# A change to a kernel

A Trainium2 kernel in raw Bass. Each change is traced through the code before it is run; then its result is given, and at the end why.

## The inputs

From the reference program:

~~~python
D_MODEL = 2048
BATCH = 1
SEQ = 256
DEPTH = 1
POOL_WIDTH = 1024
POOL_GROUPS = 4
POOL_WINDOWS = (2, 4, 8, 16)
POOL_GROUP_DIM = POOL_WIDTH // POOL_GROUPS
CONF_WIDTH = 1024
CONF_KERNEL = 31
SCONV_WIDTH = 1024
SCONV_KERNEL = 3
N_BRANCH = 3
OFF_POOL = POOL_WIDTH
OFF_CONF = OFF_POOL + 2 * CONF_WIDTH
OFF_SCONV = OFF_CONF + 3 * SCONV_WIDTH
D_IN = OFF_SCONV + N_BRANCH * D_MODEL
D_FF = 5504
FFN_KERNEL = 3
EPS = 1e-6
DEPTH_2 = 2
GRID_W = 64
CTX_LEN = 256
HD = 64
H_A = 8
D_A = H_A * HD
H_B = 12
HKV_B = 4
D_B = H_B * HD
KV_B = HKV_B * HD
H_C = 6
NOPE_C = 128
ROPE_DIM = 64
QK_C = NOPE_C + ROPE_DIM
V_C = 128
D_C = H_C * V_C
Q_LORA = 768
KV_LORA = 512
D_MIX = D_A + D_B + D_C
N_IN = 3 * D_A + D_B + 2 * KV_B + Q_LORA + KV_LORA + ROPE_DIM + D_MIX
NA_ROWS = 8
NA_COLS = 16
SW_WINDOW = 128
SW_BLOCK = 128
Q_BLOCK = 128
ROPE_BASE = 10000.0
ADA_SCALE = 0.5
NEG_INF = -1e30
_drawn_inputs = setup_inputs
def setup_inputs(seed=0):
    out = dict(first_inputs(seed))
    for name, value in second_inputs(seed + 1).items():
        if name != "x":
            out[name + "_2"] = value
    return out
def setup_inputs(seed=0):
    import zlib
    import numpy as np
    out = dict(_drawn_inputs(seed))
    spreads = {}
    factors = {'gate_b': 8.0,
     'pool_scale': 2.673,
     'conf_conv_b': 4.894,
     'conf_ln_g': 3.374,
     'conf_ln_b': 8.0,
     'ctx_2': 3.242,
     'norm_w_2': 8.0,
     'b_ada_2': 8.0,
     'qn_a_2': 8.0,
     'kn_a_2': 8.0,
     'rpb_a_2': 8.0,
     'qn_b_2': 8.0,
     'kn_b_2': 8.0,
     'sink_b_2': 8.0,
     'qa_norm_2': 8.0,
     'kva_norm_2': 8.0,
     'w_qb_2': 4.386,
     'qn_c_2': 8.0,
     'kn_c_2': 8.0}
    for name, (base, spread) in spreads.items():
        noise = np.random.default_rng([zlib.crc32(name.encode()), seed]).standard_normal(out[name].shape)
        drawn = base * np.exp(spread * noise) if base else spread * noise
        out[name] = __import__('jax').numpy.asarray(drawn.astype(out[name].dtype))
    for name, factor in factors.items():
        out[name] = (out[name] * factor).astype(out[name].dtype)
    return out
~~~

## The kernel

This version passes the check below. Parts that the changes do not touch are left out, as marked.

~~~python
from contextlib import ExitStack
import numpy as np
import concourse.bass as bass
from concourse import mybir
F32 = mybir.dt.float32
F32R = mybir.dt.float32r
ALU = mybir.AluOpType
ACT = mybir.ActivationFunctionType
AX_X = mybir.AxisListType.X
P = 128
D = 2048
S = 256
# ... lines 13 to 16 left out
QW = 8 * P
# ... lines 18 to 52 left out
def weave(quarters, mods, before=0, lags=(0, 1, 2)):
# ... lines 54 to 82 left out
ROW_WEAVE = {name: weave([2] * len(m), m) for name, m in ROW_MODS.items()}
# ... lines 84 to 147 left out
        elif name in ("z0", "z1"):
            l = int(name[1])
            own = {pos for e in Z_WEAVE[l] for pos, _ in e["pre"] + e["mods"]}
        elif name in ROW_WEAVE or name in ("c1", "out0"):
# ... lines 152 to 185 left out
def repeat(eng, count, body, peel=0):
# ... lines 187 to 198 left out
def build(nc, stream, xT, ctxT, params, consts, natten, out):
    c_dram = nc.dram_tensor("c_dram", (2, P * KD), F32, kind="Internal").ap()
    resid = nc.dram_tensor("resid_dram", (P, KD * 2 * S), F32, kind="Internal").ap()
    KIB = 1024
    at = {}
    top = [(nc.sbuf_base + 31) // 32 * 32]
    def region(name, size):
        at[name] = top[0]
# ... lines 207 to 226 left out
    X = sb("X", [KD, 2 * S], F32, "x")
# ... lines 228 to 231 left out
    qkv = sb("qkv", [12, 2 * S], F32, "q")
# ... lines 233 to 269 left out
    sq = sb("sq", [4, 2 * S], F32, "work", 0)
# ... lines 271 to 284 left out
    csq = sb("csq", [4, 2 * S], F32, "q", 12 * KIB)
# ... lines 286 to 292 left out
    with ExitStack() as ctx:
        psum = ctx.enter_context(nc.psum_tensor("psum", [P, 8, 512], F32))
        def sem(name):
            return ctx.enter_context(nc.semaphore(name))
# ... lines 297 to 300 left out
        psum_free = sem("psum_free")
# ... lines 302 to 313 left out
        h1_hi = sem("h1_hi")
        h1_lo = sem("h1_lo")
        gate_scaled = sem("gate_scaled")
        ctx_in = sem("ctx_in")
        vector_stage = sem("vector_stage")
# ... lines 319 to 324 stand in the diff
        cat_tmp = sem("cat_tmp")
        cat_hi = sem("cat_hi")
        cat_lo = sem("cat_lo")
        sig_ready = sem("sig_ready")
        sig_used = sem("sig_used")
# ... lines 330 to 396 left out
        jobs = []
        src_no = cat_no = pair_no = 0
        def job(name, srcs, n, width, scale=(), cat=(), after=None, roped=False, eps=EPS, at_=None, pairs=None):
            nonlocal src_no, cat_no, pair_no
            jobs.append(dict(name=name, srcs=srcs, n=n, width=width, scale=scale, cat=cat, after=after,
                             roped=roped, no=len(jobs), src0=src_no, cat0=cat_no, eps=eps, at=at_, pairs=pairs,
                             pair0=pair_no))
            src_no += len(srcs)
            cat_no += len(cat)
            pair_no += KD // 2 if pairs else 0
        def whole(ap):
            return (ap, ones, 0, P)
# ... lines 409 to 411 left out
        def split_no(j):
            return sum(jobs[i]["name"] in SPLIT for i in range(j))
        JOBS_OF = {}
        def group(name, fill):
            a = len(jobs)
            fill()
            JOBS_OF[name] = range(a, len(jobs))
        def rst_of(j, p0=0, p1=P):
            w = jobs[j]["width"]
            if jobs[j]["at"]:
                return jobs[j]["at"][1][p0:p1]
            return cq_rst[p0:p1, 0:w] if jobs[j]["name"] == "cq" else rst[p0:p1, j % 2, 0:w]
        def sum_of(j):
            if jobs[j]["at"]:
                c = jobs[j]["at"][0]
                return psum[:, 7, c:c + S]
            return psum[:, 4 + j % 2, 0:jobs[j]["width"]]
        def by_token(j):
            return jobs[j]["name"] == "hx1"
        hx1_factor = stat[:, 20:22]
        def running(name, acc, c, dst, pairs=None, eps=EPS):
            job(name, [whole(acc)], D, S, eps=eps, at_=(c, dst), pairs=pairs)
        group("norm1", lambda: job("norm1", [whole(X[:, k, 0:S]) for k in range(KD)], D, S))
        group("ln", lambda: job("ln", [whole(ln_sum[:, 1, :])], BR, S, at_=(0, rst[:, 1, 0:S])))
        group("norm2", lambda: running("norm2", racc[:, 0, 0:S], 0, rst[:, 0, 0:S]))
        group("hc0", lambda: running("hc0", racc[:, 0, S:2 * S], S, rst[:, 0, S:2 * S], (0, 1)))
        group("hx0", lambda: running("hx0", racc[:, 1, 0:S], 0, rst[:, 1, 0:S], (0, 0), EPS * EPS))
        group("final", lambda: running("final", racc[:, 1, S:2 * S], S, fin_rst[:, :]))
# ... lines 440 to 445 stand in the diff
                group("hc1", lambda: running("hc1", racc[:, 0, S:2 * S], S, fin_rst[:, :], (1, 1)))
            def heads(base, count, pname, width, roped):
                for k in range(count):
                    ap = qkv[:, base + k, 0:width]
                    job(pname, [(ap, halves, 0, P)], HD, width, scale=[(ap, pv(pname, l), 0, P)], roped=roped)
            def ga():
                heads(0, 4, "qn_a", chunks_w(l), False)
                heads(4, 4, "kn_a", 2 * S, False)
            group(f"a{l}", ga)
            def gb():
                heads(0, 6, "qn_b", chunks_w(l), True)
                heads(6, 2, "kn_b", 2 * S, True)
# ... lines 458 to 464 stand in the diff
            group(f"ckv{l}", lambda: lora("ckv", 6, 4, "kva_norm", ckvcat, 0))
            group(f"cq{l}", lambda: lora("cq", 0, 6, "qa_norm", hcat, 10))
        for l in range(LAYERS):
            layer_jobs(l)
        ropes, ROPES_OF = [], {}
        for l in range(LAYERS):
            for name, targets in ((f"b{l}", [qkv[:, k, 0:S] for k in range(8)]),
                                  (f"kpe{l}", [cqk[:, KR, 0:S]]),
# ... lines 473 to 476 left out
        for l in range(LAYERS):
            for name, src, base, count in ((f"a{l}", qkv, 8, 4), (f"b{l}", qkv, 8, 2), (f"c{l}", qkv, 0, 6)):
                VTS_OF[name] = range(len(vts), len(vts) + count)
                vts += [(src[:, base + k, :], k * P) for k in range(count)]
        def projections(name, l):
            w = chunks_w(l)
            tiles_, items = [], {}
            def at_(u, *item):
                items.setdefault(u, []).append(item)
            def heads_at(js, tile0):
                for n, j in enumerate(js):
                    t = tile0 + n
                    lag = 3 if l and name == "a" else 2
                    at_(t + lag, "sum", j, 0, 1)
                    at_(t + lag, "fin", j)
                    if jobs[j]["roped"]:
                        at_(t + 3, "rope", ROPES_OF[f"{name}{l}"][n])
                    at_(t + 1, "sq", j, 0, 1, t)
                    at_(t + 1, "sqlo", j)
            if name in "ab":
                nt = 12 if name == "a" else 10
                nq_, nv_ = (4, 4) if name == "a" else (6, 2)
                for t in range(nt):
                    at = ROW_WEAVE["a0"][t]["pos"] if name + str(l) == "a0" else 2 * t
                    tiles_.append((Q0[f"{name}{l}"] + at, 2, 8, hcat, 0, w if t < nq_ else 2 * S, qkv, t))
                heads_at(JOBS_OF[f"{name}{l}"], 0)
                for n, v in enumerate(VTS_OF[f"{name}{l}"]):
                    at_(nt - nv_ + n + 2, "vt", v, nt - nv_ + n)
            else:
                for t in range(11):
                    tiles_.append((Q0[f"c{l}"] + (C1_WEAVE if l else ROW_WEAVE["c0"])[t]["pos"], 2, 8, hcat, 0, 2 * S if t < 5 else w, qkv, t + 6 if t < 5 else t - 5))
                for t in range(12):
                    tiles_.append((Q0[f"kvb{l}"] + t, 1, 4, ckvcat, 0, 2 * S, cqk if t < 6 else qkv, KN + t if t < 6 else t - 6))
                for t in range(9):
# ... lines 511 to 525 stand in the diff
                for m in range(7):
                    at_(k0 + 3 + m, "cat", cq, m)
                n0 = CSQS * l
                at_(k0, "csq", n0)
                at_(k0 + 2, "col", n0)
                for h in range(H_C):
                    at_(k0 + 1 + h, "csq", n0 + 1 + h)
                    at_(k0 + 2 + h, "col", n0 + 1 + h)
                for g in range(3):
                    at_(k0 + 3 + 2 * g, "kfin", g)
                    at_(k0 + 4 + 2 * g, "spread", g)
                for n, v in enumerate(VTS_OF[f"c{l}"]):
                    at_(q0_ + n, "vt", v, v0 + n)
                for i in range(9):
                    at_(q0_ + i + 1, "csq", n0 + 7 + i)
                    at_(q0_ + i + 2, "col", n0 + 7 + i)
                    if i % 3 == 0:
# ... lines 543 to 549 stand in the diff
            return tiles_, [items.get(u, []) for u in range(steps)]
        CSQS = 16
        csqs = []
        for l in range(LAYERS):
            w_ = chunks_w(l)
            csqs.append(dict(l=l, src=qkv[:, 10, :], sel=halves[:, 0:1], col=24, width=2 * S, group=0, tile=4, psum=False))
            for h in range(H_C):
                csqs.append(dict(l=l, src=cqk[:, KN + h, :], sel=ones[:, 0:1], col=4 * (h % 2), width=2 * S, group=h // 2,
                                 tile=11 + h, psum=False))
            for i in range(9):
                t, m = i // 3, i % 3
                if m == 0:
                    csqs.append(dict(l=l, src=psum[:, BANK[T0[f"qb{l}"] + i], 0:w_], sel=halves[:, 0::HD],
                                     col=40, width=w_, group=3 + t, tile=23 + i, psum=True))
                else:
                    csqs.append(dict(l=l, src=cqk[:, 2 * t + m - 1, 0:w_], sel=ones[:, 0:1], col=32 + 4 * (m - 1), width=w_,
# ... lines 566 to 570 left out
        Y_PLACE = KD - Y_EARLY
        tiles_of_c = [projections("c", l)[0] for l in range(LAYERS)]
        def copied(first, t):
            return first + t + 1 + BANKS
        pairs, PAIRS_OF = [], {}
        biases = []
        def pair_of(l, kind, c, qt):
            q0 = P * qt
            ctx_q = qt >= 2
            k0, nk = (S, S) if ctx_q else (0, 2 * S)
            u = dict(no=len(pairs), kind=kind, c=c, nk=nk, k0=k0, q0=q0, bias=None, swa=None, sink=None,
                     scale=(QK_C if kind == "c" else HD) ** -0.5)
            halves_ = [slice(HD * a, HD * a + HD) for a in range(2)]
            if kind == "a":
                u.update(qk=[[(qkv[r, c, q0:q0 + P], qkv[r, 4 + c, k0:k0 + nk]) for r in halves_]], v=[P * c, P * c + HD],
# ... lines 586 to 589 left out
            elif kind == "b":
                t = c // 3
                u.update(qk=[[(qkv[r, c, q0:q0 + P], qkv[r, 6 + t, k0:k0 + nk]) for r in halves_]], v=[P * t, P * t + HD],
# ... lines 593 to 596 left out
            else:
                u.update(qk=[[(cqk[:, 2 * c + a, q0:q0 + P], cqk[:, KN + 2 * c + a, k0:k0 + nk]) for a in range(2)],
                             [(cqk[r, QROPE + c, q0:q0 + P], cqk[r, KR + c, k0:k0 + nk]) for r in halves_]],
# ... lines 600 to 611 left out
        def beside(kind, l):
            n, slots = len(PAIRS_OF[f"{kind}{l}"]), 4 * Z_SPLIT[l]["ab".index(kind) + 1]
            at = {2 + -(-p * (slots - 3) // (n + 1)): p for p in range(n + 2)}
            assert len(at) == n + 2 and max(at) < slots
            z0 = sum(Z_SPLIT[l][:"ab".index(kind) + 1])
            for s, p in at.items():
                assert p < 2 or pairs[PAIRS_OF[f"{kind}{l}"][p - 2]]["c"] + (0 if kind == "a" else 4) < z0 + (s - 2) // 4
            return at
        PIECE = {"pooled": 0, "sconv": 8, "acc": 16, "ffn": 32}
# ... lines 621 to 631 left out
        def _(sp):
# ... lines 633 to 654 left out
            def load(n0, i):
                for k in range(SLOTS):
                    n = n0 + SLOTS * i + k
                    sp.wait_ge(weights_used, n + 1)
                    src = stream[n] if isinstance(n, int) else \
                        stream[bass.ds(n, 1)].rearrange("a p c -> p (a c)")
                    sp.dma_start(raw[:, k, :], src).then_inc(raw_in[k], 16)
# ... lines 662 to 681 left out
        def _(act):
# ... lines 683 to 696 left out
            def squares(j, a, b):
                J = jobs[j]
                if J["name"] in SPLIT:
                    n, i = J["src0"], 2 * (split_no(j) % 2)
                    act.wait_ge(sq_used, n - (j > 0 and jobs[j - 1]["name"] in SPLIT))
                    act.activation(sq[:, i, 0:J["width"]], J["srcs"][0][0], ACT.Square)
                    act.drain()
                    act.activation(sq_hi[:, i + 1, 0:J["width"]], sq[:, i, 0:J["width"]], ACT.Copy).then_inc(sq_split, 1)
                    return
                for m in range(a, b):
                    ap, _, p0, p1 = J["srcs"][m]
                    n = J["src0"] + m
                    if n >= 4:
# ... lines 710 to 715 stand in the diff
                act.activation(r, r, ACT.Sqrt).then_inc(sqrt_ready, 1)
            def cat_hi_part(J, m):
                _, parts, cat, k = J["cat"][m]
                n = J["cat0"] + m
                act.wait_ge(cat_tmp, n + 1)
                for a, b, _, shift in parts:
                    if shift is None:
                        last = act.activation(cat[:, k, a:b], tmp[:, n % 2, a:b], ACT.Copy)
                    else:
                        last = act.activation(cat[:, k, a:b], tmp[:, n % 2, a:b], ACT.Identity, bias=shift)
                last.then_inc(cat_hi, 1)
            def run_job(j):
                J = jobs[j]
                if J["after"]:
                    act.wait_ge(vector_stage, STAGE[J["after"]])
                squares(j, 0, len(J["srcs"]))
                root(j)
                for m in range(len(J["cat"])):
                    cat_hi_part(J, m)
            def piece(n, nb, cat, k, c0):
                act.wait_ge(piece_ready, n + nb + 1)
                act.activation(pick(cat, k, c0, c0 + S), tmp[:, n % 2, 0:S], ACT.Copy).then_inc(piece_hi, 1)
            def of_tile(func, dst, bank, s, d, no, nb, bias=0.0, width=S, scale=1.0, c0=0, done=sig_ready):
                act.wait_ge(weights_used, s + d + SLOTS + 1)
                act.wait_ge(sig_used, no + nb + 1)
                act.activation(dst[:, no % 2, 0:width], psum[:, bank, c0:c0 + width], func, bias=bias,
                               scale=scale).then_inc(done, 1)
            def square(no, ring, d, srcs, scales):
                for m, (ap, scale) in enumerate(zip(srcs, scales)):
                    last = act.activation(rsq[:, ring, S * m:S * m + S], ap(), ACT.Square, scale=scale)
                last.then_inc(rsq_ready, 1)
            def pair(j, m):
                l, c = jobs[j]["pairs"]
                n = jobs[j]["pair0"] + m
# ... lines 750 to 794 left out
            for k in range(16):
                hi(C0["pool"] + k + AHEAD)
                if k % 2 == 1:
# ... lines 798 to 803 left out
                    act.drain().then_inc(psum_free, 1)
# ... lines 805 to 870 left out
            def y_hi(l, g):
# ... lines 872 to 875 left out
                at = (a + Y_PLACE) % KD
                act.activation(hcat[:, at:at + b - a, 0:chunks_w(l)], X[:, a:b, 0:chunks_w(l)], ACT.Copy).then_inc(ycat_hi, 1)
# ... lines 878 to 893 left out
            def ffn(weave_, c0, cb, n, g=0, at_=None, wide=None):
                for t, e in enumerate(weave_):
                    if wide is not None and 0 < t <= 2 * n:
                        ts = T0["ffn"] + 32 * wide + t - 1
                        act.wait_ge(weights_used, SQ[c0 + weave_[t - 1]["cpos"] + 1] + SLOTS + 1)
                        act.wait_ge(psum_free, BANKS + ts - 1)
# ... lines 900 to 907 left out
                    elif 0 < t <= 2 * n:
# ... lines 909 to 948 left out
            def projected(name, l):
                tiles_, items = projections(name, l)
                first = T0[f"{name}{l}"]
                for u, (s, nq) in enumerate(t[0:2] for t in tiles_):
                    hi(SQ.index(s) + AHEAD)
                    if name == "a" and l:
                        for m in [m for some in A1_PAIRS[u:u + 1] for m in some if m < KD // 2]:
                            pair(JOBS_OF["hc1"][0], m)
                    for_heads(items[u], first, l)
                    if nq == 2:
# ... lines 959 to 965 stand in the diff
                        n, C = it[1], csqs[it[1]]
                        if n == CSQS * l:
                            ckv = jobs[JOBS_OF[f"ckv{l}"][0]]
                            act.wait_ge(cat_lo, ckv["cat0"] + len(ckv["cat"]))
                        if C["psum"]:
                            act.wait_ge(weights_used, tiles_of_c[l][C["tile"]][0] + SLOTS + 1)
                        else:
                            act.wait_ge(psum_free, copied(first, C["tile"]))
                        if n >= 4:
                            act.wait_ge(csq_used, n - 3)
                        act.activation(csq[:, n % 4, 0:C["width"]], C["src"], ACT.Square).then_inc(csq_ready, 1)
                    elif it[0] in ("kfin", "qfin"):
                        col_root(l, it[1] + (3 if it[0] == "qfin" else 0))
                    elif it[0] == "vt":
# ... lines 980 to 982 left out
                                       psum[:, 7, :].rearrange("p (t c) -> p t c", t=4),
                                       ACT.Copy).then_inc(vt_used, 1)
                    elif it[0] == "cat" and it[2] < len(jobs[it[1]]["cat"]):
                        cat_hi_part(jobs[it[1]], it[2])
# ... lines 987 to 992 stand in the diff
                act.wait_ge(max_ready, no + 1)
                if no >= 2:
                    act.wait_ge(t_ready, no - 1)
                for h in range(2):
# ... lines 997 to 1012 left out
            def gate(l, z):
                name, t = Z_TILE[l][z]
                of_tile(ACT.Tanh, tmp, BANK[T0[name] + t], SQ[C0[name] + 2 * t + 1], 0, SIG[f"z{l}"] + z, 0,
                        width=chunks_w(l), scale=0.5)
            def z_beside(kind, l, carry):
                name, us = f"z{kind}{l}", PAIRS_OF[f"{kind}{l}"]
                at = beside(kind, l)
                z0 = sum(Z_SPLIT[l][:"ab".index(kind) + 1])
                n = Z_SPLIT[l]["ab".index(kind) + 1]
                for s in range(4 * n):
                    p = at[s] if s in at else len(us) + 1
# ... lines 1024 to 1034 left out
            for l in range(LAYERS):
# ... lines 1036 to 1052 left out
                for t, todo in enumerate(Z_CONV[l]):
                    for c in todo:
# ... lines 1055 to 1085 left out
        def _(vec):
# ... lines 1087 to 1103 left out
            def cat_lo_part(J, m):
                ap, parts, cat, k = J["cat"][m]
# ... lines 1106 to 1114 left out
            def deviation(j):
                J = jobs[j]
                r, s = (hx1_factor, psum[:, 6, 0:2]) if by_token(j) else (rst_of(j), sum_of(j))
                vec.wait_ge(sq_used, J["src0"] + len(J["srcs"]))
# ... lines 1119 to 1131 left out
            def cat_chunk(j, m):
                J = jobs[j]
                if m < len(J["cat"]):
                    ap, parts, cat, k = J["cat"][m]
# ... lines 1136 to 1173 left out
            vec.sem_inc(psum_free, BANKS)
# ... lines 1175 to 1192 left out
            def conf(i):
                for k in range(8):
# ... lines 1195 to 1206 left out
                    elif k % 4 == 1:
                        tile_done(s, d)
                        vec.tensor_tensor(half[:, 1, :], ps, rst_of(norm1), ALU.mult).then_inc(psum_free, 1)
                    else:
                        tile_done(s, d)
                        vec.tensor_tensor(half[:, 0, :], ps, rst_of(norm1), ALU.mult).then_inc(psum_free, 1)
# ... lines 1213 to 1239 left out
            for k in range(16):
                lo(C0["pool"] + k + AHEAD)
                if k % 2 == 1:
# ... lines 1243 to 1248 left out
                    shift, m, src = 1, 0, u
                    while shift < POOL_WINDOWS[t // 2]:
# ... lines 1251 to 1253 left out
                        shift, src = 2 * shift, upad[:, m, :]
# ... lines 1255 to 1262 left out
            def sconv(i):
                for k in range(24):
# ... lines 1265 to 1272 left out
                    if k % 6 == 3:
# ... lines 1274 to 1276 left out
                        vec.tensor_tensor(half[:, 0, :], psum[:, bank, 0:S], sig[:, no % 2, :],
                                          ALU.mult).then_inc(psum_free, 2)
# ... lines 1279 to 1285 left out
                    if k % 6 == 5:
# ... lines 1287 to 1289 left out
                        vec.tensor_tensor(tmp[:, n % 2, 0:S], psum[:, bank, 0:S], half[:, 1, :],
                                          ALU.mult).then_inc(psum_free, 1)
# ... lines 1292 to 1296 left out
            for k in range(2):
                lo(C0["mix"] + k + AHEAD)
                for m in range(4):
                    t = 4 * k + m
                    vec.wait_ge(mixed_hi, t + 1)
                    vec.scalar_tensor_tensor(hcat[:, KB + t, 3 * S:4 * S], psum[:, BANK[T0["mix"] + t], 0:S],
                                             pv("pool_scale", t), hcat[:, KB + t, S:2 * S].bitcast(F32), ALU.mult,
                                             ALU.subtract).then_inc(psum_free, 1)
            vec.drain().then_inc(mixed_lo, 1)
            def branch(name):
                def body(i):
                    for k in range(24):
                        s, d = Q0[name] + k, 24 * i
                        lo(C0[name] + k + AHEAD, d)
                        if k % 3 == 1:
                            t = k // 3
                            vec.wait_ge(right_ready, SIG[name] - SIG["br_c"] + t + 8 * i + 1)
                            vec.tensor_tensor(right[:, t % 2, :], psum[:, (T0[name] + 2 * t) % BANKS, 0:S],
                                              right[:, t % 2, :], ALU.add).then_inc(psum_free, 1)
                            vec.drain().then_inc(logit_ready, 1)
                        if k % 3 == 2:
                            t = k // 3
                            no = SIG[name] + t
                            acc = pick(X, 8 * i + t, S, 2 * S)
# ... lines 1321 to 1323 left out
                            vec.tensor_tensor(dst, psum[:, (T0[name] + 2 * t + 1) % BANKS, 0:S], sig[:, no % 2, :],
                                              ALU.mult).then_inc(psum_free, 1)
# ... lines 1326 to 1330 left out
                            else:
                                n = PIECE["acc"] + t
                                vec.wait_ge(piece_lo, n + 8 * i + 1)
                                vec.tensor_tensor(tmp[:, n % 2, 0:S], acc, dst, ALU.add).then_inc(piece_ready, 1)
# ... lines 1335 to 1376 left out
            def y_lo(l, g):
                a, b = YCAT[g]
                w, at = chunks_w(l), (a + Y_PLACE) % KD
                vec.wait_ge(ycat_hi, len(YCAT) * l + g + 1)
                vec.tensor_tensor(hcat[:, at:at + b - a, 2 * S:2 * S + w], X[:, a:b, 0:w],
                                  hcat[:, at:at + b - a, 0:w].bitcast(F32), ALU.subtract).then_inc(ycat_lo, 1)
# ... lines 1383 to 1420 left out
            def add_both(bank, j):
# ... lines 1422 to 1424 left out
                vec.tensor_tensor(xj, psum[:, bank, S:2 * S], xj, ALU.add).then_inc(psum_free, 1)
                vec.drain().then_inc(x_tile, 1)
            def add_up(bank, j):
                xj = pick(X, j, 0, S)
                vec.tensor_tensor(xj, psum[:, bank, 0:S], xj, ALU.add).then_inc(psum_free, 1)
# ... lines 1430 to 1432 left out
            def add_halves(bank, j):
# ... lines 1434 to 1436 left out
                vec.tensor_tensor(xj, psum[:, bank, S:2 * S], xj, ALU.add).then_inc(psum_free, 1)
# ... lines 1438 to 1477 left out
            def ffn(weave_, c0, q0, t0, cb, block0, n, g=0, at_=None, wide=None):
                for t, e in enumerate(weave_):
# ... lines 1480 to 1485 left out
                    if t < 2 * n:
# ... lines 1487 to 1489 left out
                        if wide is None:
                            vec.tensor_tensor(up[:, :], psum[:, (t0 + t) % BANKS, 0:S], rst_of(JOBS_OF["norm2"][0]),
                                              ALU.mult).then_inc(psum_free, 1)
                        else:
                            vec.wait_ge(up_right, 2 * FF_GROUP * (wide - 1) + t + 1)
                            vec.tensor_tensor(up[:, :], psum[:, (t0 + t) % BANKS, 0:S], tmp[:, t % 2, S:2 * S],
                                              ALU.add).then_inc(psum_free, 1)
# ... lines 1497 to 1568 left out
            def square_low(j):
                w, i = jobs[j]["width"], 2 * (split_no(j) % 2)
                vec.wait_ge(sq_split, split_no(j) + 1)
                vec.tensor_tensor(sq_hi[:, i, 0:w], sq[:, i, 0:w], sq_hi[:, i + 1, 0:w].bitcast(F32),
                                  ALU.subtract).then_inc(sq_ready, 1)
            def projected(name, l):
                tiles_, items = projections(name, l)
                for u, (s, nq) in enumerate(t[0:2] for t in tiles_):
# ... lines 1577 to 1596 left out
                    if name == "c" and u >= 23 and (u - 23) % 3 == 0:
                        vec.wait_ge(csq_ready, CSQS * l + 7 + u - 23 + 1)
                        vec.tensor_scalar(dst[:, j, 0:w], ps, pv("qn_cr", l), None, ALU.mult).then_inc(psum_free, 1)
                        vec.drain().then_inc(rope_in, 1)
                    else:
                        vec.tensor_copy(dst[:, j, 0:w], ps).then_inc(psum_free, 1)
# ... lines 1603 to 1684 left out
            def z_done(l, z):
# ... lines 1686 to 1688 left out
                vec.scalar_tensor_tensor(X[:, z, 0:w], tmp[:, no % 2, 0:w], 1.0, psum[:, BANK[T0[name] + t], 0:w], ALU.add,
                                         ALU.mult).then_inc(psum_free, 1)
                vec.drain().then_inc(sig_used, 1)
            def z_beside(kind, l, carry):
                name, us = f"z{kind}{l}", PAIRS_OF[f"{kind}{l}"]
                at = beside(kind, l)
# ... lines 1695 to 1721 left out
            for l in range(LAYERS):
# ... lines 1723 to 1768 left out
                def out_tile(l, j, bank, s, d):
# ... lines 1770 to 1780 left out
                    if l:
# ... lines 1782 to 1784 left out
                        vec.scalar_tensor_tensor(xj, psum[:, bank, S:2 * S], g, xj, ALU.mult, ALU.add).then_inc(psum_free, 1)
# ... lines 1786 to 1790 left out
                    last.then_inc(psum_free, 1)
                def row_products(e):
                    for pos, a in e["mods"]:
                        s, (j, n, half_) = Q0["out0"] + pos, OUT_ROWS[a]
                        vec.wait_ge(raw_in[s % SLOTS], 16 * (s // SLOTS + 1))
                        for c in range(n):
                            part = gate_half[:, c, a // 2:a // 2 + 1]
# ... lines 1798 to 1827 left out
        def _(pe):
            def weight(c, col, n=P):
                return whi[:, c % HI_SLOTS, col:col + n], wlo[:, SQ[c] % SLOTS, col:col + n]
            def tile(s, d, ts, td, cat, c0, loff, width, nq=2, nch=8, k0=0, ready=None, beside_=None, rows=(), rows_made=None, made=0):
                pe.wait_ge(psum_free, FREE[ts] + td)
# ... lines 1833 to 1850 left out
            def wide_tile(s, d, ts, td, c0, k0=0, ready=None):
                pe.wait_ge(psum_free, FREE[ts] + td)
# ... lines 1853 to 1864 left out
            def tiles(name, count, step, cat, c0, loff, width, skip=0, k0=0, wide=False):
# ... lines 1866 to 1871 left out
                if not skip:
                    repeat(pe, count // step, body)
                else:
                    body(0, skip)
                    with pe.Fori(1, count // step) as i:
# ... lines 1877 to 1895 left out
            def first_two(name, ready):
                s, t, width = C0[name], T0[name], S
                pe.wait_ge(psum_free, FREE[t + 1])
                def one(tile_, kk):
                    h, l_ = weight(s + 2 * tile_ + kk // 8, P * (kk % 8))
                    dst = psum[:, (t + tile_) % BANKS, 0:width]
                    pe.matmul(dst, h, hcat[:, kk, 0:width], start=(kk == 0), stop=False)
                    pe.matmul(dst, h, hcat[:, kk, 2 * S:2 * S + width], start=False, stop=False)
                    return pe.matmul(dst, l_, hcat[:, kk, 0:width], start=False, stop=(kk == KD - 1))
# ... lines 1905 to 1918 left out
            def pair_ready(j, kk):
                if kk % 2 == 0:
                    pe.wait_ge(h_lo, jobs[j]["pair0"] + kk // 2 + 3)
# ... lines 1922 to 1931 left out
            def sums(j, a, b):
                J = jobs[j]
                w = J["width"]
                dst = sum_of(j)
                if J["at"]:
                    pe.wait_ge(stat_ready, j)
                elif a == 0 and j >= 2:
                    pe.wait_ge(stat_ready, j - 1)
                if J["name"] in SPLIT:
                    i = 2 * (split_no(j) % 2)
                    pe.wait_ge(sq_ready, J["src0"] + 1)
                    pe.matmul(dst, halves_r[:, :], sq_hi[:, i + 1, 0:w], start=True, stop=False)
                    pe.matmul(dst, halves_r[:, :], sq_hi[:, i, 0:w], start=False, stop=True).then_inc(sq_used, 1)
                    return
                for m in range(a, b):
# ... lines 1947 to 1953 stand in the diff
                sums(j, 0, len(jobs[j]["srcs"]))
            def cat_ready(j):
                J = jobs[j]
                pe.wait_ge(cat_lo, J["cat0"] + len(J["cat"]))
            pe.sem_inc(weights_used, SLOTS)
            HC = (hcat, 0, 2 * S, S)
            pe.wait_ge(psum_free, 1)
# ... lines 1961 to 1980 left out
            for k in range(2):
                s = C0["mix"] + k
                pe.wait_ge(lo_ready, s + 1)
                for m in range(4):
                    t = 4 * k + m
                    pe.wait_ge(psum_free, FREE[T0["mix"] + t])
                    dst = psum[:, BANK[T0["mix"] + t], 0:S]
                    for c in range(2):
                        h, l_ = weight(s, P * (2 * m + c))
                        src = thirdcat[:, 2 * (t // 2) + c, :]
                        pe.matmul(dst, h, src[:, 0:S], start=(c == 0), stop=False)
                        pe.matmul(dst, h, src[:, S:2 * S], start=False, stop=False)
                        last = pe.matmul(dst, l_, src[:, 0:S], start=False, stop=(c == 1))
                last.then_inc(weights_used, 1)
            def branch(name, cat, c0, loff, k0):
                def body(i):
                    for t in range(8):
                        s, ts = C0[name] + 24 * i + 3 * t, T0[name] + 16 * i + 2 * t
                        wide_tile(s, 0, ts, 0, 0)
                        tile(s + 2, 0, ts + 1, 0, cat, c0, loff, S, nq=1, k0=k0)
# ... lines 2001 to 2004 left out
            def ln_at(t):
# ... lines 2006 to 2008 left out
                elif t == 7:
                    run_job(JOBS_OF["ln"][0])
            pe.wait_ge(piece_lo, PIECE["acc"] + 2)
# ... lines 2012 to 2016 left out
            wide_tile(C0["wo"], 0, T0["wo"], 0, S, ready=lambda q: pe.wait_ge(piece_lo, PIECE["acc"] + 8 * q + 8 + 2))
# ... lines 2018 to 2022 left out
            def down_tile(s, d, ts, td, nch):
                pe.wait_ge(psum_free, FREE[ts] + td)
# ... lines 2025 to 2028 left out
            def late(q0, d, t0, td, nch, ready, halved):
                for first in (True, False):
                    if not first:
                        ready()
                    for t in range(LATE):
                        if first:
                            pe.wait_ge(psum_free, t0 + t + td + 1)
# ... lines 2036 to 2080 left out
            def projected(name, l):
                tiles_, items = projections(name, l)
                first = T0[f"{name}{l}"]
                for u, (s, nq, nch, cat, k0, w) in enumerate(t[0:6] for t in tiles_):
# ... lines 2085 to 2088 left out
                    if name == "a" and l and u == 4:
                        ready = lambda q: pe.wait_ge(h_lo, jobs[JOBS_OF["hc1"][0]]["pair0"] + 4 * q + 4 + 2)
# ... lines 2091 to 2100 left out
            def for_heads(todo, first, l):
                for it in todo:
                    if it[0] == "sum":
                        sums(it[1], it[2], it[3])
                    elif it[0] == "col":
# ... lines 2106 to 2108 left out
                        if n == CSQS * l:
                            pe.wait_ge(stat_ready, JOBS_OF[f"cq{l}"][0] + 1)
# ... lines 2111 to 2117 left out
                    elif it[0] == "spread":
# ... lines 2119 to 2122 left out
                        else:
                            pe.wait_ge(rot_used, ROPES_OF[f"kpe{l}"][0] + 1)
# ... lines 2125 to 2138 left out
                    elif it[0] == "vt":
                        n, t = it[1], it[2]
                        pe.wait_ge(psum_free, copied(first, t))
# ... lines 2142 to 2186 left out
            def z_beside(kind, l, carry):
                name, us = f"z{kind}{l}", PAIRS_OF[f"{kind}{l}"]
                at = beside(kind, l)
# ... lines 2190 to 2201 left out
            def token_sums(j):
                J = jobs[j]
                pe.wait_ge(stat_ready, j)
                pe.wait_ge(sq_ready, J["src0"] + 1)
# ... lines 2206 to 2210 left out
                last.then_inc(sq_used, 1)
# ... lines 2212 to 2217 left out
            def last_out0(c, quarters=(0, 1), between=None):
                s, bank = C0["out0"] + OUT_WEAVE[-1]["cpos"], 5 if c else BANK[T0["out0"] + KD - 1]
                if not c:
                    pe.wait_ge(psum_free, FREE[T0["out0"] + KD - 1])
# ... lines 2222 to 2235 left out
            def out_chunks(l, t, a, b, rows=()):
                s, ts, w = C0[f"out{l}"] + 2 * t, T0[f"out{l}"] + t, chunks_w(l)
                dst = psum[:, BANK[ts], 0:w]
                if a == 0:
                    pe.wait_ge(psum_free, FREE[ts])
                for kk in range(a, b):
                    if kk in (a, 8):
                        pe.wait_ge(lo_ready, s + kk // 8 + 1)
                    if kk in [first for first, _ in YCAT]:
                        pe.wait_ge(ycat_lo, len(YCAT) * l + sum(first <= kk for first, _ in YCAT))
# ... lines 2246 to 2259 left out
            for l in range(LAYERS):
                w = chunks_w(l)
                e = Z_WEAVE[l][0]
                if l == 0:
                    pe.wait_ge(h_lo, jobs[JOBS_OF["hc0"][0]]["pair0"] + KD // 2 + 2)
                    pe.wait_ge(psum_free, T0["z0"] + 2)
# ... lines 2266 to 2286 left out
                pe.wait_ge(psum_free, BANKS + 1 + max(t for t in q_tiles if BANK[t] in (S_BANK, S_BANK + 1)))
# ... lines 2288 to 2318 left out
        def _(pool):
            def piece(n, nb, cat, k, c0, loff):
                pool.wait_ge(piece_hi, n + nb + 1)
                pool.tensor_tensor(pick(cat, k, c0 + loff, c0 + loff + S), tmp[:, n % 2, 0:S],
                                   pick(cat, k, c0, c0 + S).bitcast(F32), ALU.subtract).then_inc(piece_lo, 1)
# ... lines 2324 to 2362 left out
            def add_square(no, ring, d, acc):
                pool.wait_ge(rsq_ready, no + d + 1)
                pool.tensor_tensor(acc, acc, rsq[:, ring, 0:acc.shape[-1]], ALU.add)
# ... lines 2366 to 2370 left out
            pool.drain().then_inc(sq_ready, 1)
            for t in range(KD):
                piece(PIECE["acc"] + t, 0, hcat, t, S, 2 * S)
# ... lines 2374 to 2381 left out
            pool.drain().then_inc(sq_ready, 1)
# ... lines 2383 to 2388 left out
            pool.drain().then_inc(sq_ready, 1)
# ... lines 2390 to 2414 left out
            pool.drain().then_inc(sq_ready, 2)
# ... lines 2416 to 2424 left out
            def crow0_load(half_):
                src = c_dram[:, QW * half_:QW * half_ + QW].unsqueeze(0).to_broadcast([P, 2, QW])
                pool.dma_start(crow0[:, :, :], src).then_inc(crow0_in, 16)
            def square_low(j):
                w, i = jobs[j]["width"], 2 * (split_no(j) % 2)
# ... lines 2430 to 2435 stand in the diff
                pool.dma_start(r, X[:, :, 0:S]).then_inc(spilled, 16)
                if l == 0:
                    pool.wait_ge(c_stored, 16)
                    crow0_load(0)
                else:
                    pool.dma_start(crow1[:, :], c_dram[0].unsqueeze(0).to_broadcast([P, P * KD])).then_inc(crow1_in, 16)
                for j in JOBS_OF["a1"] if l else ():
                    square_low(j)
                pool.wait_ge(vt_used, VTS_OF[f"a{l}"][1] + 1)
                biases_in(f"a{l}")
                for j in JOBS_OF["b1"] if l else ():
                    square_low(j)
# ... lines 2448 to 2453 stand in the diff
                    pool.dma_start(crow[:, :], c_dram[0].unsqueeze(0).to_broadcast([P, P * KD])).then_inc(crow_in, 16)
                for a, b, done in ((0, 8, 4), (8, KD, len(YCAT))):
                    pool.wait_ge(ycat_lo, len(YCAT) * l + done)
                    pool.dma_start(X[:, a:b, 0:S], r[:, a:b, :]).then_inc(resid_in[a // 8], 16)
                    if l == 0:
                        pool.dma_start(X[:, a:b, S:2 * S], ctxT[:, a:b, :]).then_inc(resid_in[a // 8], 16)
                if l == 0:
# ... lines 2461 to 2464 left out
                    pool.drain().then_inc(sq_ready, 1)
                    add_square(RS["out0"] + KD, KD % 2, 0, racc[:, 0, S:2 * S])
                    pool.drain().then_inc(sq_ready, 1)
# ... lines 2468 to 2473 left out
def _stream(w):
# ... lines 2475 to 2508 left out
    for l in range(LAYERS):
        u = w["w_in_2"][l]
        qa, ka, va, qb, kb, vb, cq, ckv, kpe, z = np.split(
            u, [512, 1024, 1536, 2304, 2560, 2816, 3584, 4096, 4160], axis=1)
        zq = _quarters(np.concatenate([z[:, :512], _heads(z[:, 512:1280], 1), z[:, 1280:]], axis=1))
        na, nb = Z_SPLIT[l][0], sum(Z_SPLIT[l][:2])
# ... lines 2515 to 2519 left out
        cw = _quarters(np.concatenate([ckv, kpe, kpe, cq], axis=1))
# ... lines 2521 to 2527 left out
        put(_quarters(np.concatenate([part for t in range(0, H_C, 2) for part in (
# ... lines 2529 to 2616 left out
~~~

## The check

Each version is built for the chip and then run in the instruction-level simulator with its race detector on. The run must end, and the outputs must be finite and agree with the reference within bounds. A version can fail by a data race, a semaphore race, a deadlock, NaN or inf, wrong values, a read of memory that it has not written, or a refusal by the build. The simulator fills memory that was never written with NaN and refuses most reads of bytes that still belong to an earlier tile. The race detector takes semaphore waits and drains, with what follows from them, as order. Queue order serves between TensorE's matmuls and transposes, except in the row-tile case below; on another engine it does not order a compute instruction's write after an earlier compute instruction's read, whatever the distance. It also counts as data races, when nothing orders them, two engines on one PSUM bank and 32-partition quadrant, reads included; two matmuls from different row tiles of one tiling mode into one bank and quadrant; and two Pool instructions in which different Q7 cores both read or both write the same 16 partitions, the cores being counted from each operand's start partition. A wait on an engine's compute instruction covers its earlier compute instructions. Most reads of SBUF or PSUM bytes last written under another tensor's name are refused, padding included.

## Change 1, to the kernel above

~~~diff
--- before.py
+++ after.py
@@ -319,6 +319,8 @@
         sq_ready = sem("sq_ready")
         sq_used = sem("sq_used")
         sq_split = sem("sq_split")
+        part_ready = sem("part_ready")
+        part_used = sem("part_used")
         halves_in = sem("halves_in")
         stat_ready = sem("stat_ready")
         sqrt_ready = sem("sqrt_ready")
@@ -440,6 +442,9 @@
         def chunks_w(l):
             return 2 * S if l == 0 else S
         QROPE, KN, KR = 6, 9, 15
+        LORA_SUMS = {"ckv": (3,), "cq": (2, 3)}
+        LORA_ADDS = {"ckv": (0, 3), "cq": (3, 4)}
+        LORA_BASE = {"ckv": 6, "cq": 0}
         def layer_jobs(l):
             if l:
                 group("hx1", lambda: running("hx1", racc[:, 0, 0:S], 0, psum[:, 7, 0:S], (1, 0)))
@@ -458,7 +463,7 @@
             group(f"b{l}", gb)
             def lora(name, base, count, pname, cat, first):
                 w = chunks_w(l) if name == "cq" else 2 * S
-                srcs = [whole(qkv[:, base + k, 0:w]) for k in range(count)]
+                srcs = [whole(sq[:, n, 0:w]) for n in LORA_SUMS[name]]
                 pieces = [(qkv[:, base + k, 0:w], [(0, w, pv(pname, count * l + k), None)], cat, first + k)
                           for k in range(count)]
                 job(name, srcs, P * count, w, cat=pieces)
@@ -511,15 +516,16 @@
                     tiles_.append((Q0[f"qb{l}"] + t, 1, 6, hcat, 10, w, cqk, QROPE + t // 3 if t % 3 == 0 else 2 * (t // 3) + t % 3 - 1))
                 k0, v0, q0_ = 11, 17, 23
                 ckv, cq = JOBS_OF[f"ckv{l}"][0], JOBS_OF[f"cq{l}"][0]
-                at_(4, "sq", ckv, 0, 4, 3)
-                at_(5, "sum", ckv, 0, 4)
+                for m in range(4):
+                    at_(m + 1, "part", ckv, m, l, m)
+                at_(5, "sum", ckv, 0, 1)
                 at_(5, "fin", ckv)
                 for m in range(5):
                     at_(6 + m, "cat", ckv, m)
-                at_(9, "sq", cq, 0, 3, 7)
-                at_(10, "sum", cq, 0, 3)
-                at_(k0, "sq", cq, 3, 6, 10)
-                at_(k0 + 1, "sum", cq, 3, 6)
+                for m in range(6):
+                    at_(6 + m, "part", cq, m, l, 5 + m)
+                at_(k0, "sum", cq, 0, 1)
+                at_(k0 + 1, "sum", cq, 1, 2)
                 at_(k0 + 1, "fin", cq)
                 at_(k0 + 1, "kpe")
                 at_(k0 + 2, "rope", ROPES_OF[f"kpe{l}"][0])
@@ -543,7 +549,7 @@
                         at_(q0_ + i + 2, "rope", ROPES_OF[f"qc{l}"][i // 3])
                     if i % 3 == 2:
                         at_(q0_ + i + 2, "qfin", i // 3)
-            order = ("sum", "kpe", "fin", "rope", "vt", "cat", "col", "kfin", "spread", "qfin", "sq", "csq", "sqlo")
+            order = ("sum", "kpe", "fin", "rope", "vt", "cat", "col", "kfin", "spread", "qfin", "sq", "part", "csq", "sqlo")
             for u in items:
                 items[u].sort(key=lambda it: order.index(it[0]))
             steps = max(len(tiles_), max(items) + 1)
@@ -710,6 +716,21 @@
                         after = J["src0"] if j and jobs[j - 1]["name"] in SPLIT else 0
                         act.wait_ge(sq_used, max(n - 3, after))
                     act.activation(sq[p0:p1, n % 4, 0:J["width"]], ap, ACT.Square).then_inc(sq_ready, 1)
+            def lora_square(j, m, l):
+                J = jobs[j]
+                a0, adds = LORA_ADDS[J["name"]]
+                src = qkv[:, LORA_BASE[J["name"]] + m, 0:J["width"]]
+                if m == 0:
+                    act.activation(J["srcs"][0][0], src, ACT.Square).then_inc(part_ready, 1)
+                elif m <= adds:
+                    a = 7 * l + a0 + m - 1
+                    if a >= 2:
+                        act.wait_ge(part_used, a - 1)
+                    act.activation(sq[:, a % 2, 0:J["width"]], src, ACT.Square).then_inc(part_ready, 1)
+                else:
+                    act.wait_ge(part_used, 7 * l + a0 + adds)
+                    act.wait_ge(sq_used, J["src0"])
+                    act.activation(J["srcs"][1][0], src, ACT.Square).then_inc(sq_ready, 1)
             def root(j):
                 act.wait_ge(stat_ready, j + 1)
                 r = hx1_factor if by_token(j) else rst_of(j)
@@ -959,7 +980,7 @@
                         hi(SQ.index(s) + 1 + AHEAD)
                 return items[len(tiles_):]
             def for_heads(todo, first, l):
-                for it in sorted(todo, key=lambda it: it[0] not in ("sq", "csq")):
+                for it in sorted(todo, key=lambda it: it[0] not in ("sq", "part", "csq")):
                     if it[0] == "fin":
                         root(it[1])
                     elif it[0] == "csq":
@@ -987,6 +1008,9 @@
                     elif it[0] == "sq":
                         act.wait_ge(psum_free, copied(first, it[4]))
                         squares(it[1], it[2], it[3])
+                    elif it[0] == "part":
+                        act.wait_ge(psum_free, copied(first, it[4]))
+                        lora_square(it[1], it[2], l)
             def probabilities(no):
                 u = pairs[no]
                 b, nk = 2 * (no % 2), u["nk"]
@@ -1947,7 +1971,7 @@
                     _, sel, p0, p1 = J["srcs"][m]
                     n = J["src0"] + m
                     pe.wait_ge(sq_ready, n + 1)
-                    src = J["srcs"][m][0] if J["at"] else sq[p0:p1, n % 4, 0:w]
+                    src = J["srcs"][m][0] if J["at"] or J["name"] in LORA_SUMS else sq[p0:p1, n % 4, 0:w]
                     pe.matmul(dst, sel[p0:p1], src, start=(m == 0),
                               stop=(m == len(J["srcs"]) - 1)).then_inc(sq_used, 1)
             def run_job(j):
@@ -2430,6 +2454,15 @@
                 pool.wait_ge(sq_split, split_no(j) + 1)
                 pool.tensor_tensor(sq_hi[:, i, 0:w], sq[:, i, 0:w], sq_hi[:, i + 1, 0:w].bitcast(F32),
                                    ALU.subtract).then_inc(sq_ready, 1)
+            def lora_adds(l, name, j):
+                a0, adds = LORA_ADDS[name]
+                acc, w = jobs[j]["srcs"][0][0], jobs[j]["width"]
+                for m in range(1, adds + 1):
+                    a = 7 * l + a0 + m - 1
+                    pool.wait_ge(part_ready, 9 * l + (0 if name == "ckv" else 4) + m + 1)
+                    pool.tensor_tensor(acc, acc, sq[:, a % 2, 0:w], ALU.add)
+                    pool.drain().then_inc(part_used, 1)
+                pool.drain().then_inc(sq_ready, 1)
             for l in range(LAYERS):
                 r = resid.rearrange("p (k t) -> p k t", k=KD)[:, :, 0:S]
                 pool.wait_ge(vector_stage, STAGE["out0" if l else "x_ffn"])
@@ -2448,6 +2481,9 @@
                 if l == 0:
                     pool.wait_ge(gate0_mods, ROW_CHUNKS)
                     crow0_load(1)
+                for name in ("ckv", "cq"):
+                    lora_adds(l, name, JOBS_OF[f"{name}{l}"][0])
+                if l == 0:
                     pool.wait_ge(gate0_mods, 2 * ROW_CHUNKS)
                     pool.dma_start(crow_ctx[:, :], c_dram[1].unsqueeze(0).to_broadcast([P, P * KD])).then_inc(crow_in, 16)
                     pool.wait_ge(vt_used, VTS_OF["c0"][-1] + 1)
~~~

### Trace

1. The hunks, in order.
 - New semaphores `part_ready` and `part_used`.
 - Tables: `LORA_SUMS` (ckv slot 3; cq slots 2, 3), `LORA_ADDS` (first add, count), `LORA_BASE`.
 - `lora`: `srcs` become slots of `sq` (one for ckv, two for cq) instead of 4 and 6 rows of `qkv`, so `src0` shifts.
 - `projections`: "part" items replace "sq"; the sums become `ckv 0,1`, `cq 0,1` and `cq 1,2`.
 - `order` and the `for_heads` sort learn "part".
 - ScalarE gains `lora_square`.
 - TensorE `sums` reads `J["srcs"][m][0]` for these jobs.
 - Pool gains `lora_adds`, called before the wait for `2 * ROW_CHUNKS`.

2. Sources and tiles. Row t<5 of c fills `qkv` 6..10 and rows 5..10 fill 0..5. ckv part m reads `qkv[6+m]` after `copied(first, m)`, and cq part m reads `qkv[m]` after `copied(first, 5+m)`, for m=0 through 5. The indices match. Rows 0..5 are refilled only by kvb tiles 6..11 at steps 17..22, after the cq sum, so the reads are over by then.

3. Counts of `part_ready`. ckv gives 4 (m=0..3). cq gives 5 (m=0..4), because m=5 increments `sq_ready`. That is 9 per layer. Pool waits `9*l + (0 or 4) + m + 1`: for l=0, ckv m=1 waits 2 and m=3 waits 4; cq m=1 waits 6 and m=4 waits 9; for l=1, cq m=4 waits 18. Each covers both the accumulator's first square and the part. ScalarE alone increments this semaphore.

4. Counts of `part_used`. Adds are 3 + 4 = 7 per layer. Part a uses slot a%2 and waits `a - 1`: a=2 waits 1 (add 0 done), a=6 waits 5 (add 4 done), and a=7 in layer 1, slot 1, waits 6 (add 5 done). The slot is always drained before its rewrite. Only Pool increments.

5. Is a wait lost on the b jobs' use of `sq`? The removed `squares` path waited `sq_used >= max(n - 3, after)`; `lora_square` m=0 and a<2 wait on neither. The b jobs run "fin" at step t+2, at most step 9 of ten tiles, and `root` waits `stat_ready, j + 1`. `deviation` on VectorE first waits `sq_used, J["src0"] + len(J["srcs"])`. ScalarE has therefore seen every b sum finish before c begins, so slots 0..3 are free of TensorE, and of the low-part subtractions that preceded those sums. Other tensors in region "work" are in omitted lines.

6. Slots 2 and 3. ckv accumulates in slot 3 and TensorE reads it at step 5. cq m=0 writes slot 2 at step 6, a different slot. cq m=5 rewrites slot 3 after `act.wait_ge(sq_used, J["src0"])`, which counts the ckv matmul. Closed.

7. Pool legality. `acc` and `sq[:, a % 2, 0:w]` are F32 in SBUF, start at partition 0 and have equal widths (512, or 256 for cq in layer 1). A drain sits between successive adds on `acc`. No PSUM is touched.

8. Can Pool's new place deadlock? ckv's sum at step 5 needs Pool past `gate0_mods, ROW_CHUNKS` and past the b waits. `crow0_load(1)` is still issued before `lora_adds`, so the second half of the row products has its data. Part of the first half appears to belong to a0, which has a `ROW_WEAVE`; the lines that increment `gate0_mods` are left out. The later load of `crow_ctx` waits for adds that end by about step 11, and nothing in those adds depends on `crow_in`. ScalarE's m=5 waits for add 6, whose part m=4 was issued one step before. No cycle shows.

9. `sq_ready`, the semaphore that two engines raise for cq. Let n = `src0` of cq. TensorE waits `sq_ready, n + 1` for slot 2, then `n + 2` for slot 3. One increment is Pool's last line, `pool.drain().then_inc(sq_ready, 1)`. The other is ScalarE's `act.activation(J["srcs"][1][0], src, ACT.Square).then_inc(sq_ready, 1)`. Does anything order ScalarE's after Pool's?
 ScalarE waits `part_used, 7 * l + a0 + adds`, which is 7 for l=0 and 14 for l=1. That value is raised by the drain inside the loop, `pool.drain().then_inc(part_used, 1)`. Pool's `sq_ready` increment is on a separate, later drain. So the wait orders ScalarE after the last add, but not after Pool's signal.
 The other wait, `sq_used >= src0`, is met by the ckv matmul and says nothing of cq. The `copied` wait concerns VectorE. After part_used=7, Pool's second drain and ScalarE's square run unordered.

10. What follows for the waits. `sq_ready >= n + 1` can be met by Pool's increment or by ScalarE's. Either way the bytes of slot 2 are complete, because the last add was drained before `part_used`; at `n + 2` both increments are in. The values come out right and no data access is unordered. Yet the wait can be met by different increments, which is what the check counts as a semaphore race. The Trainium skill's big-picture page says engines synchronize only through semaphores, so the drain's usual shortness gives no order here.

11. ckv by the same test. Its only `sq_ready` increment is Pool's. The last b increment is before TensorE's last b sum, which ScalarE has seen (step 5), and Pool sees ScalarE through `part_ready`. The next increment from ScalarE is cq m=5, held by `sq_used >= src0`. This one is ordered.

12. TensorE. The cq sum spans steps 11 and 12, with `start` at m=0 and `stop` at m=1, in the bank from `sum_of`, as an open group did before. Each matmul adds one to `sq_used`, matching the new `len(srcs)` of 1 and 2 in `deviation`.

13. Weighing. Counts, slots and legality close. What remains is step 9: two unordered increments of `sq_ready` from Pool and ScalarE, with a TensorE wait that either can satisfy, in both layers. The data is protected, so the forecast is a report of a semaphore race rather than of data or values. Some doubt remains over whether the detector reports so harmless a pair.

Verdict before the run: it fails with a semaphore race (chance of passing: 27 in 100).

### Result

The version failed with a semaphore race.

~~~text
SemaphoreRace: Activation (I-4429) increments semaphore 132:sq_ready from 39 to 40 and is not ordered after PE (I-27756)'s wait for it >= 39, which can be met by Pool (I-34463) (incremented it to 39) and also by this update: on hardware the wait may pass after either.
~~~

## Trying a fix

Step 9 found this. The message's update to 40 is `lora_square`'s m=5 increment in layer 0; Pool's increment to 39 follows `part_used`. A repair must put Pool's `sq_ready` signal before the final `part_used` signal, so that ScalarE's existing wait covers it.

~~~diff
--- before.py
+++ after.py
@@ -2462,6 +2462,7 @@
                     pool.wait_ge(part_ready, 9 * l + (0 if name == "ckv" else 4) + m + 1)
                     pool.tensor_tensor(acc, acc, sq[:, a % 2, 0:w], ALU.add)
+                    if m == adds:
+                        pool.drain().then_inc(sq_ready, 1)
                     pool.drain().then_inc(part_used, 1)
-                pool.drain().then_inc(sq_ready, 1)
             for l in range(LAYERS):
                 r = resid.rearrange("p (k t) -> p k t", k=KD)[:, :, 0:S]
~~~

ScalarE's wait for `part_used` at 7 or 14 now covers the earlier drain that raises `sq_ready`, so its own increment follows the one counted by TensorE. Both totals stay unchanged, and the last add is still drained before either signal. No wait is added, so no new cycle appears. A pass is likely; the main risk is a second fault in a left-out user of `sq` or its region that this race hid. Chance of passing: 84 in 100.

The patched version passed the check.

The run confirms that the race is gone and that no second fault shows in the simulator; the patched version was not run on a chip. The patch cures the fault: it orders the two signals themselves. The try's "must" is too strong: ordering ScalarE's increment after TensorE's wait for the first cq slot would also meet the rule. It gives up the overlap of ScalarE's last cq square with Pool's ready signal. The ckv signals are swapped too, which ckv did not need, since only Pool raises `sq_ready` there.

## Why change 1 failed

An increment that a wait for at least a count did not count is safe when it is ordered after that wait, or after the increments that the wait counted. Before the change ScalarE alone raised `sq_ready` for ckv and cq, so its own order sufficed.

A chip would not be harmed by this race. ScalarE's increment itself follows the last add, because the `part_used` signal it waits for is on a drain after that add, and the Trainium skill's PSUM page says a drain waits for the engine to go fully idle. Slot 2 is complete whichever increment arrives first, and the wait for the second slot needs both.

The trace in hindsight. The trace's forecast was right, and for the reported cause. Step 9 decided it by separating the two Pool drains, and step 10 showed the data protected while the wait stayed ambiguous. The counts 9, 7, 18 and 14 recompute.

The result settles step 13's doubt whether the checker reports a pair that does no harm to the data: it does. The patched version shows no deadlock in the simulator, which supports step 8. That step leaned on left-out `gate0_mods` lines and on a guess ("appears to belong to a0"). Step 5 left the other tensors of region "work" open; the passing run reports no fault there.

To carry over. When a change makes two engines raise one counting semaphore, check that the second increment is ordered after the consumer's wait for the first, or after the first increment itself. Being ordered after the first engine's data, through another semaphore raised earlier, is not enough.
